# A change to a kernel

A Trainium2 kernel in raw Bass. Each change is traced through the code before it is run; then its result is given, and at the end why.

## The inputs

From the reference program:

~~~python
D_MODEL = 1024
BATCH = 1
SEQ = 512
DEPTH = 2
EPS = 1e-6
RWKV_HEADS = 8
RWKV_HEAD_DIM = 64
RWKV_DIM = RWKV_HEADS * RWKV_HEAD_DIM
DECAY_LORA = 64
AAA_LORA = 64
GATE_LORA = 160
RWKV_IN = 3 * RWKV_DIM + DECAY_LORA + AAA_LORA + GATE_LORA
GN_EPS = 64e-5
MLA_HEADS = 4
MLA_NOPE = 64
MLA_ROPE = 32
MLA_QK = MLA_NOPE + MLA_ROPE
MLA_V = 64
MLA_DIM = MLA_HEADS * MLA_V
Q_LORA = 192
KV_LORA = 128
MLA_IN = Q_LORA + KV_LORA + MLA_ROPE
ROPE_THETA = 10000.0
Q_BLOCK = 128
GMLP_GROUPS = 4
GMLP_GROUP_DIM = 64
GMLP_DIM = GMLP_GROUPS * GMLP_GROUP_DIM
CHUNK = 128
GMLP_IN = 2 * GMLP_DIM
N_IN = RWKV_IN + MLA_IN + GMLP_IN
D_MIX = RWKV_DIM + MLA_DIM + GMLP_DIM
MEM_TOKENS = 256
MEM_HEADS = 4
MEM_HEAD_DIM = 64
MEM_DIM = MEM_HEADS * MEM_HEAD_DIM
N_GROUPS = 4
EXPERTS_PER_GROUP = 8
N_EXPERTS = N_GROUPS * EXPERTS_PER_GROUP
TOP_K = 2
D_EXPERT = 512
MOE_BLOCK = 128
kernel_name = 'hybrid_rwkv7_mla_gmlp_memxattn_hmoe'
~~~

The reference program's inputs, by name, type and shape:

~~~text
x: float32 [1, 512, 1024]
mem: float32 [1, 256, 1024]
positions: int32 [1, 512]
norm_mix_g: float32 [2, 1024]
w_in: float32 [2, 1024, 2688]
shift_mu: float32 [2, 1824]
rwkv_w0: float32 [2, 512]
rwkv_w_up: float32 [2, 64, 512]
rwkv_a0: float32 [2, 512]
rwkv_a_up: float32 [2, 64, 512]
rwkv_g_up: float32 [2, 160, 512]
rwkv_k_k: float32 [2, 512]
rwkv_k_a: float32 [2, 512]
rwkv_r_k: float32 [2, 8, 64]
rwkv_ln_g: float32 [2, 512]
rwkv_ln_b: float32 [2, 512]
mla_q_norm_g: float32 [2, 192]
mla_w_uq: float32 [2, 192, 384]
mla_kv_norm_g: float32 [2, 128]
mla_w_ukv: float32 [2, 128, 512]
mla_q_g: float32 [2, 96]
mla_k_g: float32 [2, 96]
gmlp_v_norm_g: float32 [2, 256]
gmlp_ws: float32 [2, 4, 128, 128]
gmlp_b: float32 [2, 4, 128]
w_out: float32 [2, 1024, 1024]
mem_norm_g: float32 [1024]
mem_w_kv: float32 [1024, 512]
mem_k_g: float32 [64]
norm_mem_g: float32 [2, 1024]
mem_w_q: float32 [2, 1024, 256]
mem_q_g: float32 [2, 64]
mem_w_o: float32 [2, 256, 1024]
norm_ffn_g: float32 [2, 1024]
moe_w_group: float32 [2, 1024, 4]
moe_b_group: float32 [2, 4]
moe_w_expert: float32 [2, 1024, 32]
moe_b_expert: float32 [2, 32]
moe_w1: float32 [2, 32, 1024, 512]
moe_w3: float32 [2, 32, 1024, 512]
moe_w2: float32 [2, 32, 512, 1024]
~~~

## The kernel

This version passes the check below. Parts that the changes do not touch are left out, as marked.

~~~python
import numpy as np
import concourse.bass as bass
from concourse import mybir
from contextlib import ExitStack
F32 = mybir.dt.float32
I32 = mybir.dt.int32
ALU = mybir.AluOpType
ACT = mybir.ActivationFunctionType
AX = mybir.AxisListType.X
P = 128
DEPTH, SEQ, D = 2, 512, 1024
NT = SEQ // P
KD = D // P
MEM = 256
RC = 4
RH, RN = 8, 64
HEADS = 4
QK, NOPE, HALF = 96, 64, 16
NG, NE, EPG = 4, 32, 8
DE = 512
HM = DE // P
CAP = 64
# ... lines 23 to 44 left out
        self.sem, self.n = sem, 0
    def on(self, eng):
        def step(ins):
            self.n += 1
            ins.then_inc(self.sem, 1)
            eng.wait_ge(self.sem, self.n)
        return step
def build(nc, xT_d, memT_d, pos_d, inv_d, colp_d, memcol_d, w_in_d, lora_d, gup_d, gup2_d, wuq_d, wukv_d, wsT_d,
          gb_d, w_out_d, wkv_d, wm_d, wr_d, br_d, we_d, out_d):
    ctx = ExitStack()
    with ctx:
        ys_d = nc.dram_tensor("expert_rows", (NE * CAP, D), F32, kind="Internal").ap()
        def sb(name, shape, dt=F32):
            return ctx.enter_context(nc.sbuf_tensor(name, shape, dt))
        stage = []
        held = [ExitStack()]
        def sem(name):
            stage.append(held[0].enter_context(nc.semaphore(name)))
            return stage[-1]
# ... lines 64 to 81 left out
        B = [ctx.enter_context(nc.psum_tensor(f"bank{i}", [P, 512], F32)) for i in range(8)]
        xT = sb("xT", [P, KD, SEQ])
        hT = sb("hT", [P, KD, SEQ])
        ring = sb("ring", [P, 6, 4096])
        arena = sb("arena", [P, 10880])
        ident = sb("ident", [P, P])
        ones_mean = sb("ones_mean", [P, P])
        ones = sb("ones", [P, P])
        head_sum = sb("head_sum", [P, P])
        head_mean = sb("head_mean", [P, P])
# ... lines 92 to 99 stand in the diff
        slot0 = sb("slot0", [P, NE])
        epsc = sb("epsc", [P, 3])
# ... lines 102 to 108 left out
        wr = sb("wr", [P, KD, NG + NE])
        brb = sb("brb", [P, NG + NE])
# ... lines 111 to 115 left out
        small = sb("small", [P, 640])
        smalli = sb("smalli", [P, 64], I32)
        rT = arena[:, 0:2048].rearrange("p (c t) -> p c t", c=RC)
        kT = arena[:, 2048:4096].rearrange("p (c t) -> p c t", c=RC)
# ... lines 120 to 128 left out
        def ring_view(unit, first, n):
            return ring[:, unit, first:first + n]
# ... lines 131 to 147 left out
        vch, ach, gch = Chain(s_vc), Chain(s_ac), Chain(s_gp)
# ... lines 149 to 152 left out
        with nc.Block() as block:
# ... lines 154 to 163 left out
            def _(eng):
                g = gch.on(eng)
                def fill(t, v):
                    g(eng.memset(t, v))
                def keep(t, pattern, base, cm, op, other):
                    g(eng.affine_select(out=t, in_=t, compare_op=op, fill=other, base=base, pattern=pattern,
                                        channel_multiplier=cm))
# ... lines 171 to 182 left out
                keep(mask4[:, 1, :], [[1, P]], 0, -1, ALU.is_gt, 0.0)
                keep(mask4[:, 2, :], [[1, P]], 0, -1, ALU.is_ge, 0.0)
# ... lines 185 to 199 stand in the diff
                        fill(head_pick[64 * e:64 * e + 64, c, 2 * c + e:2 * c + e + 1], 1.0)
                fill(scan_keep[:, :], 1.0)
# ... lines 202 to 299 left out
        vch, ach, gch = Chain(s_vc), Chain(s_ac), Chain(s_gp)
        s_par = layer_sem("params_loaded")
        s_sq, s_sqd = layer_sem("squares"), layer_sem("squares_summed")
        s_rt, s_h = layer_sem("norm_root"), layer_sem("h_ready")
# ... lines 304 to 307 left out
        s_e = [layer_sem(f"expert_weights{u}") for u in range(6)]
        with nc.Fori(0, DEPTH) as layer:
# ... lines 310 to 409 left out
            with nc.Block() as block:
# ... lines 411 to 580 left out
                def _(eng):
# ... lines 582 to 625 left out
                    for i in range(NT):
# ... lines 627 to 631 left out
                        last.then_inc(s_pj, 1)
# ... lines 633 to 643 stand in the diff
            Stmp = ring_view(4, 1024, 256).rearrange("p (c t) -> p c t", c=RC)
            STb = [ap.rearrange("p (c t) -> p c t", c=RC) for ap in (ring_view(4, 3328, 512), h_flat[:, 3072:3584])]
            s_bz, s_wb, s_kv = sem("state_blocks_zeroed"), sem("tril_ak_v"), sem("state_kv")
# ... lines 647 to 665 stand in the diff
                    def outputs(n):
                        s, tok = n % 2, slice(n * P, (n + 1) * P)
                        for c in range(RC):
# ... lines 669 to 672 left out
                            for m, Z in ((3, fours(Vt[s])), (2, fours(flat(Um)))):
                                for e in range(2):
                                    rows = slice(64 * e, 64 * e + 64)
                                    last = nc.tensor.matmul(B[6 + s][rows, o], Z[:, c, rows],
                                                            big[s][:, 2 * c + e, m, :], start=n == 0 and m == 3,
# ... lines 678 to 684 stand in the diff
                            for q, src in enumerate((vT, BT, kT)):
# ... lines 686 to 746 stand in the diff
                                                        Vt[s][:, h * 64:(h + 1) * 64], start=True, stop=True)
                            last.then_inc(s_wb, 1)
                        for s in range(2):
                            n = n0 + s
                            tok = slice(n * P, (n + 1) * P)
                            eng.wait_ge(s_xa, levels + 20 + 2 * (s + 1))
                            if n:
                                eng.wait_ge(s_stc, n)
# ... lines 755 to 776 left out
                            if n < NT - 1:
                                for h in range(RH):
                                    rows = slice(64 * (h % 2), 64 * (h % 2) + 64)
# ... lines 780 to 783 left out
                        outputs(n0 + 1)
                @block.gpsimd
# ... lines 786 to 807 stand in the diff
                        for s in range(2):
                            n = n0 + s
                            eng.wait_ge(s_u, n + 1)
                            eng.activation(flat(Um), B[2][:, :], ACT.Copy).then_inc(s_uc, 1)
                            if s:
                                eng.wait_ge(s_y, n)
                                eng.activation(rT[:, :, (n - 1) * P:n * P], fours(B[6][:, :]),
                                               ACT.Copy).then_inc(s_yc, 1)
                        eng.wait_ge(s_y, n0 + 2)
                        eng.activation(rT[:, :, (n0 + 1) * P:(n0 + 2) * P], fours(B[7][:, :]),
                                       ACT.Copy).then_inc(s_yc, 1)
                @block.vector
                def _(eng):
                    v = vch.on(eng)
                    k = 0
# ... lines 823 to 862 stand in the diff
                                eng.wait_ge(s_w, n)
                                eng.wait_ge(s_wbc, n + 1)
# ... lines 865 to 876 left out
                            for e in range(2):
                                rows = slice(64 * e, 64 * e + 64)
# ... lines 879 to 1400 left out
            GE = 4
            GS = GE * CAP
            selg = [arena[:, 4096 + 1024 * z:5120 + 1024 * z].rearrange("p (i s) -> p i s", i=NT) for z in range(2)]
            xgg = [hT[:, 4 * z:4 * z + 4, :].rearrange("p c t -> p (c t)").rearrange("p (k s) -> p k s", k=KD)
# ... lines 1405 to 1407 left out
            hid = [arena[:, 7680 + 256 * u:7936 + 256 * u].rearrange("p (m s) -> p m s", m=HM) for u in range(2)]
# ... lines 1409 to 1414 stand in the diff
                                    for z in range(5)]
            rankm = arena[:, 10512:10656].rearrange("p (e i) -> p e i", i=NT)
            rank = arena[:, 10656:10784].rearrange("p (i n) -> p i n", i=NT)
            gmax, gsum, m1, m2, ratio, gate1, gate2, idx, slot = [small[:, 4 * z:4 * z + 4] for z in range(9)]
            eg, goh, gt = [small[:, 64 + 16 * z:80 + 16 * z].rearrange("p (i n) -> p i n", i=NT) for z in range(3)]
            gates = em
            cntf = small[:, 128:160]
# ... lines 1422 to 1430 stand in the diff
            s_sel, s_g, s_ua = sem("selection"), sem("gathered"), sem("up_half_done")
            s_xg, s_mu, s_hr, s_th = sem("tokens_ready"), sem("up_done"), sem("up_copied"), sem("up_flipped")
# ... lines 1433 to 1435 left out
            def bc(ap, n):
                return ap.unsqueeze(2).to_broadcast([P, NT, n])
            def row(ap, n):
                return ap.unsqueeze(1).to_broadcast([P, NT, n])
            with nc.Block() as block:
                @block.sync
                def _(eng):
                    for j in range(3):
                        load_unit(eng, 1, j, 1, s_e[3 + j])
# ... lines 1445 to 1458 stand in the diff
                            kk = 4 * (z % 2) + k
# ... lines 1460 to 1472 left out
                    last.then_inc(s_rk, 1)
# ... lines 1474 to 1479 stand in the diff
                                       ACT.Copy).then_inc(s_htc, 1)
# ... lines 1481 to 1485 left out
                def _(eng):
# ... lines 1487 to 1493 stand in the diff
                        v(eng.tensor_tensor(out, src, bc(best, n), ALU.is_ge))
# ... lines 1495 to 1500 left out
                    eng.sem_inc(s_gd, 1)
# ... lines 1502 to 1509 left out
                    eng.sem_inc(s_rt2, 1)
                    v(eng.tensor_tensor(ratio, m2, m1, ALU.subtract))
                    eng.sem_inc(s_ed, 1)
# ... lines 1513 to 1519 left out
                    v(eng.tensor_scalar(tmp, M, 1e5, -1e5, ALU.mult, ALU.add))
# ... lines 1521 to 1556 stand in the diff
                        last = nc.tensor.matmul(B[0][CAP * half:CAP * half + CAP, :], sel0[:, i, :],
# ... lines 1558 to 1577 left out
            def pe_up_half(u, x, half, bank):
                for k in range(4 * half, 4 * half + 4):
                    for j in range(2):
                        last = nc.tensor.matmul(bank[CAP * j:CAP * j + CAP, :], x[:, k, :], up_w(u, j, k),
                                                start=k == 0, stop=k == KD - 1)
                return last
# ... lines 1584 to 1604 left out
            with nc.Block() as block:
                @block.sync
                def _(eng):
                    eng.sem_inc(s_yo[0], 32)
                    eng.sem_inc(s_yo[1], 32)
                    def turn(g, u, more):
                        z = u % 2
                        if more:
                            eng.wait_ge(s_ua, GE * g + (u + 1))
                            load_unit(eng, z, 0, GE * g + (u + 2), s_e[3 * z])
                            eng.wait_ge(s_mu, GE * g + (u + 1))
                            load_unit(eng, z, 1, GE * g + (u + 2), s_e[3 * z + 1])
                            eng.wait_ge(s_dn, GE * g + (u + 1))
                            load_unit(eng, z, 2, GE * g + (u + 2), s_e[3 * z + 2])
                        eng.wait_ge(s_ys, GE * g + (u + 3))
                        store_rows(eng, z, GE * g + u)
# ... lines 1621 to 1625 left out
                    for z in range(2):
# ... lines 1627 to 1648 stand in the diff
                            if u >= 2:
                                eng.wait_ge(s_xg, GE * g + (GE + u - 1))
                            pe_gather_k(1 - z, 2 * u, b_gather[u % 2])
                        eng.wait_ge(s_hr, GE * g + (u + 1))
                        pe_flip(b_flip[w], hr[w]).then_inc(s_th, 1)
                        if more:
                            pe_gather_k(1 - z, 2 * u + 1, b_gather[u % 2]).then_inc(s_g, 1)
                        eng.wait_ge(s_e[3 * w + 2], 32 * g + 16 * (u // 2 + 1))
# ... lines 1657 to 1669 stand in the diff
                        w = u % 2
                        eng.wait_ge(s_mu, GE * g + (u + 1))
                        eng.activation(hr[w], b_up[w][:, :], ACT.Copy).then_inc(s_hr, 1)
                        eng.wait_ge(s_th, GE * g + (u + 1))
                        eng.activation(sg[w], up_half(b_flip[w], 0), ACT.Silu).then_inc(s_sg, 1)
# ... lines 1675 to 1679 left out
                def _(eng):
                    eng.sem_inc(s_ys, 2)
                    select(eng, 0, rankm[:, 0:GE, :]).then_inc(s_sel, 1)
                    select(eng, 1, rankm[:, GE:2 * GE, :]).then_inc(s_sel, 1)
# ... lines 1684 to 1689 stand in the diff
                        eng.wait_ge(s_yo[w], 64 * g + 32 * (u // 2 + 1))
                        eng.tensor_copy(ysb[w], b_down[w][:, :]).then_inc(s_ys, 1)
                    def turn(g, z, u, more):
                        w = u % 2
                        eng.wait_ge(s_sg, GE * g + (u + 1))
                        eng.tensor_tensor(hid[w], sg[w], up_half(b_flip[w], 1), ALU.mult).then_inc(s_hd, 1)
                        if more:
                            eng.wait_ge(s_g, GE * g + (GE + u + 1))
                            eng.tensor_copy(xg_out(1 - z, u), b_gather[u % 2][:, :]).then_inc(s_xg, 1)
                            if u == 0:
                                select(eng, z, rankm[:, bass.ds(GE * (g + 2), GE), :]).then_inc(s_sel, 1)
                        rows_out(g, u)
# ... lines 1702 to 1742 left out
                                                 stop=True).then_inc(o_sem["add"], 1)
# ... lines 1744 to 1773 left out
                                eng.wait_ge(o_sem["add"], k + 1)
# ... lines 1775 to 1825 left out
    L = DEPTH
# ... lines 1827 to 1847 left out
    wr = np.concatenate([i["moe_w_group"], i["moe_w_expert"]], 2).reshape(L, 8, P, NG + NE).transpose(0, 2, 1, 3)
# ... lines 1849 to 1887 left out
~~~

## The check

Each version is built for the chip and then run in the instruction-level simulator with its race detector on. The run must end, and the outputs must be finite and agree with the reference within bounds. A version can fail by a data race, a semaphore race, a deadlock, NaN or inf, wrong values, a read of memory that it has not written, or a refusal by the build. The simulator fills memory that was never written with NaN and refuses most reads of bytes that still belong to an earlier tile.

## Change 1, to the kernel above

~~~diff
--- before.py
+++ after.py
@@ -92,8 +92,9 @@
         before = sb("before", [P, P])
         mask4 = sb("mask4", [P, 4, P])
         causal = sb("causal", [P, P])
-        pair1 = sb("pair1", [P, P])
-        lvl = sb("lvl", [P, 6, 64])
+        pair = sb("pair", [P, 32])
+        eye = sb("eye", [P, 64])
+        lvl = sb("lvl", [P, 5, 32])
         scan_keep = sb("scan_keep", [P, SEQ])
         head_pick = sb("head_pick", [P, RC, 32])
         slot_iota = sb("slot_iota", [P, SEQ])
@@ -185,15 +186,20 @@
                 keep(mask4[:, 3, :], [[1, P]], 0, -1, ALU.is_ge, 0.0)
                 fill(causal[:, :], 0.0)
                 keep(causal[:, :], [[-1, P]], 0, 1, ALU.is_ge, -BIG)
-                fill(pair1[:, :], 0.0)
-                v = pair1[:, :].rearrange("p (a b) -> p a b", b=2)[:, :, 0]
-                keep(v, [[-2, 64]], -1, 1, ALU.not_equal, 1.0)
-                fill(lvl[:, :, :], 1.0)
-                for L in range(6):
+                wide = arena[:, 0:384].rearrange("p (l t) -> p l t", l=6)
+                fill(wide[:, 5, :], 0.0)
+                keep(wide[:, 5, :], [[-2, 64]], -1, 1, ALU.not_equal, 1.0)
+                fill(wide[:, 0:5, :], 1.0)
+                for L in range(5):
                     b = 2 << L
-                    v = lvl[:, L, :].rearrange("p (a j) -> p a j", j=b)
+                    v = wide[:, L, :].rearrange("p (a j) -> p a j", j=b)
                     keep(v, [[-2 * b, 64 // b], [0, b]], 0, 1, ALU.is_ge, 0.0)
                     keep(v, [[2 * b, 64 // b], [0, b]], b, -1, ALU.is_gt, 0.0)
+                for R in (slice(0, 64), slice(64, P)):
+                    odd = slice(R.start // 2, R.stop // 2)
+                    g(eng.tensor_copy(lvl[R, :, :], wide[R, 0:5, odd]))
+                    g(eng.tensor_copy(pair[R, :], wide[R, 5, odd]))
+                    g(eng.tensor_copy(eye[R, :], ident[R, R]))
                 fill(head_pick[:, :, :], 0.0)
                 for c in range(RC):
                     for e in range(2):
@@ -633,11 +639,13 @@
                         if n in between:
                             between[n]()
             big = [ring[:, n, :].rearrange("p (h m t) -> p h m t", h=RH, m=4) for n in range(2)]
-            XL = [ring_view(2, 1024 * n, 1024).rearrange("p (h t) -> p h t", h=RH) for n in range(2)]
-            XU = [ring_view(2, 2048 + 1024 * n, 1024).rearrange("p (h t) -> p h t", h=RH) for n in range(2)]
+            XU = [ring_view(2, 1024 * n, 1024).rearrange("p (h t) -> p h t", h=RH) for n in range(2)]
+            XUc = ring_view(2, 2048, 1024).rearrange("p (h t) -> p h t", h=2 * RH)
+            XLc = ring_view(2, 3072, 1024).rearrange("p (h t) -> p h t", h=2 * RH)
             h_flat = hT[:, :, :].rearrange("p k t -> p (k t)")
             Vt, Bt, Kt = [[h_flat[:, 512 * (3 * n + q):512 * (3 * n + q) + 512] for n in range(2)] for q in range(3)]
-            T1 = [ring_view(4, 1280 + 1024 * n, 1024).rearrange("p (h t) -> p h t", h=RH) for n in range(2)]
+            T1c = ring_view(4, 1280, 512).rearrange("p (h t) -> p h t", h=2 * RH)
+            T1j = ring_view(4, 1792, 1024).rearrange("p (h t) -> p h t", h=2 * RH)
             Wm = [ap.rearrange("p (h t) -> p h t", h=RH) for ap in (ring_view(4, 0, 512), h_flat[:, 3584:4096])]
             Um = ring_view(4, 512, 512).rearrange("p (h t) -> p h t", h=RH)
             ST = ring_view(5, 0, 256).rearrange("p (c t) -> p c t", c=RC)
@@ -647,19 +655,36 @@
             s_wbc = sem("tril_ak_v_copied")
             s_tr, s_tc = sem("chunk_transposed"), sem("chunk_copied")
             s_g4, s_gm = sem("products_done"), sem("products_masked")
+            s_a0, s_am = sem("a_products_done"), sem("a_products_kept")
+            s_xi, s_xz = sem("inverse_start_by_pool"), sem("inverse_zeroed")
             s_x0, s_xt, s_xc = sem("inverse_start"), sem("inverse_flipped"), sem("inverse_flip_copied")
-            s_xd = sem("inverse_flipped_by_dve")
+            s_xd, s_xe = sem("inverse_flipped_by_dve"), sem("inverse_diagonal_copied")
             s_t1, s_tm, s_u1, s_xa = sem("level_a"), sem("level_a_masked"), sem("level_b"), sem("level_added")
             s_w, s_wc, s_u, s_uc = sem("w_done"), sem("w_copied"), sem("u_done"), sem("u_copied")
             s_y, s_yc, s_st, s_stc = sem("y_done"), sem("y_copied"), sem("state_done"), sem("state_kept")
-            def odd4(ap, L):
+            HALVES = (slice(0, 64), slice(64, P))
+            def odd(ap, L):
                 return ap.rearrange("p h (a two j) -> p h a two j", two=2, j=2 << L)[:, :, :, 1, :]
+            def odd1(ap, L):
+                return ap.rearrange("p (a two j) -> p a two j", two=2, j=2 << L)[:, :, 1, :]
+            def packed(ap, L):
+                return ap.rearrange("p (h a j) -> p h a j", h=4, j=2 << L)
+            def packed1(ap, L):
+                return ap.rearrange("p (a j) -> p a j", j=2 << L)
             def four(ap):
                 return ap.rearrange("p (h t) -> p h t", h=4)
             def quarter(ap, q):
-                return ap[q // 2][:, 4 * (q % 2):4 * (q % 2) + 4, :]
-            def level_rows(L):
-                return slice(0, 64) if L == 5 else slice(0, P)
+                return ap[:, 4 * q:4 * q + 4, :]
+            def start_block(eng, step, s):
+                for R in HALVES:
+                    step(eng.tensor_tensor(even(XLc[R, RH * s:RH * s + RH, :]), even(big[s][R, :, 0, R]),
+                                           pair[R, :].unsqueeze(1).to_broadcast([64, RH, 32]), ALU.mult))
+                x = even(XLc[:, RH * s:RH * s + RH, :])
+                return eng.tensor_tensor(x, x, even1(eye[:, :]).unsqueeze(1).to_broadcast([P, RH, 32]), ALU.add)
+            def even(ap):
+                return ap.rearrange("p h (a two) -> p h a two", two=2)[:, :, :, 0]
+            def even1(ap):
+                return ap.rearrange("p (a two) -> p a two", two=2)[:, :, 0]
             with nc.Block() as block:
                 @block.tensor
                 def _(eng):
@@ -678,7 +703,34 @@
                                                             stop=m == 2)
                         last.then_inc(s_y, 1)
                     for n0 in (0, 2):
-                        flips, turned, levels = 8 * (n0 // 2), 16 * (n0 // 2), 24 * (n0 // 2)
+                        flips, turned, levels = 4 * (n0 // 2), 16 * (n0 // 2), 24 * (n0 // 2)
+                        if n0:
+                            eng.wait_ge(s_wbc, 2)
+                            eng.wait_ge(s_stc, 2)
+                        for s in range(2):
+                            n = n0 + s
+                            tok = slice(n * P, (n + 1) * P)
+                            for c in range(RC):
+                                g = RH * n + 2 * c
+                                if g >= 8 and g % 4 == 0:
+                                    eng.wait_ge(s_am, g // 4 - 1)
+                                for e in range(2):
+                                    rows = slice(64 * e, 64 * e + 64)
+                                    o = ((g + e) % 4) * P
+                                    last = nc.tensor.matmul(B[(g // 4) % 2][:, o:o + P], AT[rows, c, tok],
+                                                            BT[rows, c, tok], start=True, stop=True)
+                                if c % 2:
+                                    last.then_inc(s_a0, 1)
+                                if g >= 4:
+                                    eng.wait_ge(s_gm, g - 2)
+                                for m, (lt, rt) in enumerate(((kT, AT), (BT, rT), (kT, rT))):
+                                    for e in range(2):
+                                        rows = slice(64 * e, 64 * e + 64)
+                                        last = nc.tensor.matmul(B[2 + (g + e) % 4][:, m * P:(m + 1) * P],
+                                                                lt[rows, c, tok], rt[rows, c, tok], start=True,
+                                                                stop=True)
+                                last.then_inc(s_g4, 1)
+                        eng.wait_ge(s_am, 2 * n0 + 4)
                         for s in range(2):
                             n = n0 + s
                             tok = slice(n * P, (n + 1) * P)
@@ -686,61 +738,57 @@
                                 i = 3 * n + q
                                 if i >= 2:
                                     eng.wait_ge(s_tc, i - 1)
-                                if n0 and q == 0 and s == 0:
-                                    eng.wait_ge(s_wbc, 2)
-                                    eng.wait_ge(s_stc, 2)
                                 for c in range(RC):
                                     last = nc.tensor.transpose(B[i % 2][:, c * P:(c + 1) * P], src[:, c, tok],
                                                                ident[:, :])
                                 last.then_inc(s_tr, 1)
-                            for h in range(RH):
-                                g = RH * n + h
-                                rows = slice(64 * (h % 2), 64 * (h % 2) + 64)
-                                if g >= 4:
-                                    eng.wait_ge(s_gm, g - 3)
-                                bank = B[2 + g % 4]
-                                a_, b_ = AT[rows, h // 2, tok], BT[rows, h // 2, tok]
-                                k_, r_ = kT[rows, h // 2, tok], rT[rows, h // 2, tok]
-                                for m, (lt, rt) in enumerate(((a_, b_), (k_, a_), (b_, r_), (k_, r_))):
-                                    last = nc.tensor.matmul(bank[:, m * P:(m + 1) * P], lt, rt, start=True, stop=True)
-                                last.then_inc(s_g4, 1)
-                        eng.wait_ge(s_x0, n0 + 2)
+                        eng.wait_ge(s_tc, 3 * n0 + 6)
+                        eng.wait_ge(s_gm, RH * n0 + 2 * RH)
                         if n0:
                             eng.wait_ge(s_yc, 2)
-                        for q in range(4):
-                            for h in range(4):
-                                last = nc.tensor.transpose(B[4 + (q + 2) % 4][:, h * P:(h + 1) * P],
-                                                           quarter(XL, q)[:, h, :], ident[:, :])
-                            last.then_inc(s_xt, 1)
-                        eng.wait_ge(s_tc, 3 * n0 + 6)
-                        for L in range(6):
-                            m = level_rows(L)
+                        for L in range(5):
                             for q in range(4):
                                 if L:
                                     eng.wait_ge(s_xa, levels + 4 * (L - 1) + q + 1)
-                                if L == 5:
-                                    for h in range(4):
-                                        last = nc.tensor.transpose(B[4 + q][:, h * P:(h + 1) * P],
-                                                                   quarter(XU, q)[:, h, :], ident[:, :])
-                                    last.then_inc(s_xt, 1)
-                                if L == 0:
-                                    eng.wait_ge(s_xc, flips + q + 1)
-                                for h in range(4):
-                                    last = nc.tensor.matmul(B[q][m, h * P:(h + 1) * P],
-                                                            big[q // 2][:, 4 * (q % 2) + h, 0, m],
-                                                            quarter(XU, q)[:, h, :], start=True, stop=True)
+                                else:
+                                    eng.wait_ge(s_x0, n0 + q // 2 + 1)
+                                for i in range(4):
+                                    for R in HALVES:
+                                        last = nc.tensor.matmul(packed1(B[q][R, i * 32:(i + 1) * 32], L),
+                                                                big[q // 2][R, 4 * (q % 2) + i, 0, R],
+                                                                odd1(XUc[R, 4 * q + i, :], L), start=True, stop=True)
                                 last.then_inc(s_t1, 1)
                             for q in range(4):
                                 eng.wait_ge(s_tm, levels + 4 * L + q + 1)
-                                if 1 <= L <= 4:
+                                if L:
                                     eng.wait_ge(s_xd, turned + 4 * (L - 1) + q + 1)
-                                else:
-                                    eng.wait_ge(s_xc, flips + 4 + (q + 1 if L else 0))
-                                for h in range(4):
-                                    last = nc.tensor.matmul(B[4 + q][m, h * P:(h + 1) * P],
-                                                            quarter(XL, q)[m, h, m],
-                                                            quarter(T1, q)[m, h, :], start=True, stop=True)
+                                for i in range(4):
+                                    for R in HALVES:
+                                        last = nc.tensor.matmul(B[4 + q][R, i * 32:(i + 1) * 32], XLc[R, 4 * q + i, :],
+                                                                T1c[R, 4 * q + i, :], start=True, stop=True)
                                 last.then_inc(s_u1, 1)
+                        for q in range(4):
+                            s = q // 2
+                            eng.wait_ge(s_xa, levels + 16 + q + 1)
+                            eng.wait_ge(s_xe, n0 + s + 1)
+                            for i in range(4):
+                                last = nc.tensor.transpose(B[4 + q][0:64, i * 64:(i + 1) * 64],
+                                                           XU[s][0:64, 4 * (q % 2) + i, 0:64], ident[0:64, 0:64])
+                            last.then_inc(s_xt, 1)
+                            for i in range(4):
+                                last = nc.tensor.matmul(B[q][0:64, i * 64:(i + 1) * 64],
+                                                        big[s][64:128, 4 * (q % 2) + i, 0, 0:64],
+                                                        XU[s][64:128, 4 * (q % 2) + i, 64:128], start=True, stop=True)
+                            last.then_inc(s_t1, 1)
+                        for q in range(4):
+                            eng.wait_ge(s_tm, levels + 20 + q + 1)
+                            eng.wait_ge(s_xc, flips + q + 1)
+                            for i in range(4):
+                                last = nc.tensor.matmul(B[4 + q][0:64, i * 64:(i + 1) * 64], XLc[0:64, 4 * q + i, :],
+                                                        T1j[0:64, 4 * q + i, :], start=True, stop=True)
+                            last.then_inc(s_u1, 1)
+                        if n0 == 0:
+                            eng.wait_ge(s_xz, 1)
                         for s in range(2):
                             for h in range(RH):
                                 last = nc.tensor.matmul(B[s][:, h * 64:(h + 1) * 64], big[s][:, h, 1, :],
@@ -786,22 +834,43 @@
                 def _(eng):
                     eng.memset(STb[0], 0.0).then_inc(s_bz, 1)
                     eng.memset(STb[1], 0.0).then_inc(s_bz, 1)
+                    g = gch.on(eng)
+                    for n0 in (0, 2):
+                        if n0:
+                            eng.wait_ge(s_xa, 24)
+                        for R in HALVES:
+                            g(eng.tensor_copy(XLc[R, :, :].rearrange("p h (a two) -> p h a two", two=2)[:, :, :, 1],
+                                              eye[R, :].rearrange("p (a two) -> p a two", two=2)[:, :, 1]
+                                              .unsqueeze(1).to_broadcast([64, 2 * RH, 32])))
+                        eng.wait_ge(s_am, 2 * n0 + 2)
+                        start_block(eng, g, 0).then_inc(s_xi, 1)
+                        if n0 == 0:
+                            eng.memset(XU[0][64:128, :, 0:64], 0.0)
+                            eng.memset(XU[1][64:128, :, 0:64], 0.0).then_inc(s_xz, 1)
                 @block.scalar
                 def _(eng):
                     for n0 in (0, 2):
                         if n0:
                             eng.wait_ge(s_y, n0)
+                        for G in range(2 * n0, 2 * n0 + 4):
+                            eng.wait_ge(s_a0, G + 1)
+                            o = 4 * (G % 2)
+                            eng.activation(big[G // 2 % 2][:, o:o + 4, 0, :], four(B[G % 2][:, :]),
+                                           ACT.Copy).then_inc(s_am, 1)
                         for i in range(3 * n0, 3 * n0 + 6):
                             dst = (Vt, Bt, Kt)[i % 3][(i // 3) % 2]
                             eng.wait_ge(s_tr, i + 1)
                             eng.activation(dst, B[i % 2][:, :], ACT.Copy).then_inc(s_tc, 1)
+                        for s in range(2):
+                            eng.wait_ge(s_xa, 24 * (n0 // 2) + 12 + 2 * (s + 1))
+                            for R in HALVES:
+                                last = eng.activation(XU[s][R, :, R.start:R.start + 32],
+                                                      XUc[R, RH * s:RH * s + RH, 0:32], ACT.Copy)
+                            last.then_inc(s_xe, 1)
                         for q in range(4):
-                            eng.wait_ge(s_xt, 4 * n0 + q + 1)
-                            eng.activation(quarter(XU, q), four(B[4 + (q + 2) % 4][:, :]),
+                            eng.wait_ge(s_xt, 2 * n0 + q + 1)
+                            eng.activation(quarter(XLc, q)[0:64], four(B[4 + q][0:64, 0:256]),
                                            ACT.Copy).then_inc(s_xc, 1)
-                        for q in range(4):
-                            eng.wait_ge(s_xt, 4 * n0 + 4 + q + 1)
-                            eng.activation(quarter(XL, q), four(B[4 + q][:, :]), ACT.Copy).then_inc(s_xc, 1)
                         for s in range(2):
                             eng.wait_ge(s_wb, n0 + s + 1)
                             eng.activation(flat(Wm[s]), B[s][:, :], ACT.Copy).then_inc(s_wbc, 1)
@@ -823,40 +892,57 @@
                     for n0 in (0, 2):
                         if n0:
                             eng.wait_ge(s_y, n0)
+                        def start_flip(s):
+                            return eng.transpose(XUc[:, RH * s:RH * s + RH, :].rearrange("p h t -> p (h t)"),
+                                                 XLc[:, RH * s:RH * s + RH, :].rearrange("p h t -> p (h t)"))
                         for s in range(2):
                             n = n0 + s
                             for h in range(RH):
                                 g = RH * n + h
-                                eng.wait_ge(s_g4, g + 1)
-                                eng.tensor_tensor(big[s][:, h, :, :],
-                                                  B[2 + g % 4][:, :].rearrange("p (m t) -> p m t", m=4),
-                                                  mask4[:, :, :], ALU.mult).then_inc(s_gm, 1)
-                            eng.wait_ge(s_gm, RH * (n + 1))
-                            v(eng.tensor_tensor(XL[s], big[s][:, :, 0, :],
-                                                pair1[:, :].unsqueeze(1).to_broadcast([P, RH, P]), ALU.mult))
-                            eng.tensor_tensor(XL[s], XL[s], ident[:, :].unsqueeze(1).to_broadcast([P, RH, P]),
-                                              ALU.add).then_inc(s_x0, 1)
+                                eng.wait_ge(s_g4, g // 2 + 1)
+                                eng.tensor_tensor(big[s][:, h, 1:4, :],
+                                                  B[2 + g % 4][:, 0:3 * P].rearrange("p (m t) -> p m t", m=3),
+                                                  mask4[:, 1:4, :], ALU.mult).then_inc(s_gm, 1)
+                                if s and h == 5:
+                                    eng.wait_ge(s_xi, n0 // 2 + 1)
+                                    start_flip(0).then_inc(s_x0, 1)
+                        eng.wait_ge(s_am, 2 * n0 + 4)
+                        v(start_block(eng, v, 1))
+                        start_flip(1).then_inc(s_x0, 1)
                         def turn_blocks(q):
                             eng.wait_ge(s_xa, k - 3 + q)
-                            eng.transpose(quarter(XL, q).rearrange("p h t -> p (h t)"),
-                                          quarter(XU, q).rearrange("p h t -> p (h t)")).then_inc(s_xd, 1)
-                        for L in range(6):
-                            m = level_rows(L)
-                            shape = [m.stop, 4, 32 >> L, 2 << L]
+                            eng.transpose(quarter(XLc, q).rearrange("p h t -> p (h t)"),
+                                          quarter(XUc, q).rearrange("p h t -> p (h t)")).then_inc(s_xd, 1)
+                        for L in range(5):
                             for q in range(4):
                                 k += 1
                                 eng.wait_ge(s_t1, k)
-                                eng.tensor_tensor(odd4(quarter(T1, q)[m], L), odd4(four(B[q][m, :]), L),
-                                                  lvl[m, L, :].rearrange("p (a j) -> p a j", j=2 << L)
-                                                  .unsqueeze(1).to_broadcast(shape), ALU.mult).then_inc(s_tm, 1)
+                                eng.tensor_tensor(quarter(T1c, q), four(B[q][:, 0:P]),
+                                                  lvl[:, L, :].unsqueeze(1).to_broadcast([P, 4, 32]),
+                                                  ALU.mult).then_inc(s_tm, 1)
                             for q in range(4):
                                 eng.wait_ge(s_u1, k - 3 + q)
-                                x = odd4(quarter(XU, q)[m], L)
-                                eng.tensor_tensor(x, odd4(four(B[4 + q][m, :]), L), x, ALU.add).then_inc(s_xa, 1)
-                                if L < 4 and q:
-                                    turn_blocks(q - 1)
+                                if L < 4:
+                                    x = odd(quarter(XUc, q), L)
+                                    eng.tensor_tensor(x, packed(B[4 + q][:, 0:P], L), x, ALU.add).then_inc(s_xa, 1)
+                                    if q:
+                                        turn_blocks(q - 1)
+                                    continue
+                                for R in HALVES:
+                                    last = eng.tensor_tensor(
+                                        XU[q // 2][R, 4 * (q % 2):4 * (q % 2) + 4, R.start + 32:R.stop],
+                                        four(B[4 + q][R, 0:P]), quarter(XUc, q)[R, :, 32:64], ALU.add)
+                                last.then_inc(s_xa, 1)
                             if L < 4:
                                 turn_blocks(3)
+                        for q in range(4):
+                            k += 1
+                            eng.wait_ge(s_t1, k)
+                            eng.tensor_copy(quarter(T1j, q)[0:64], four(B[q][0:64, 0:256])).then_inc(s_tm, 1)
+                        for q in range(4):
+                            eng.wait_ge(s_u1, k - 3 + q)
+                            eng.tensor_copy(XU[q // 2][0:64, 4 * (q % 2):4 * (q % 2) + 4, 64:128],
+                                            four(B[4 + q][0:64, 0:256])).then_inc(s_xa, 1)
                         for s in range(2):
                             n = n0 + s
                             if n:
@@ -1409,6 +1495,7 @@
             ysb = [arena[:, 8192 + 512 * u:8704 + 512 * u] for u in range(2)]
             sel0 = arena[:, 4096:4352].rearrange("p (i s) -> p i s", i=NT)
             xr0 = arena[:, 9216:9728]
+            lgT = arena[0:36, 9216:9728]
             xg0, spread = hT[:, 0, :], hT[:, 1, :]
             lg = arena[:, 9728:9872].rearrange("p (i n) -> p i n", i=NT)
             em, oh1, oh2, M, tmp = [arena[:, 9872 + 128 * z:10000 + 128 * z].rearrange("p (i n) -> p i n", i=NT)
@@ -1422,9 +1509,10 @@
             slots_i = [smalli[:, 4 * k:4 * k + 4] for k in range(2)]
             MORE = 2 * SEQ // CAP
             more_e, more_b, more_n = smalli[0:1, 16:16 + MORE], smalli[0:1, 32:32 + MORE], smalli[0:1, 48:49]
-            more_x, more_cum = cntf[0:1, :], small[0:1, 160:192]
+            more_x, more_cum, more_c = cntf[0:1, :], small[0:1, 160:192], small[0:1, 224:256]
             more_f, more_s = small[0:1, 192:192 + MORE], small[0:1, 208:208 + MORE]
-            more_t = arena[0:1, 4096:4096 + MORE * NE].rearrange("p (j e) -> p j e", e=NE)
+            more_t = arena[0:1, 9216:9216 + MORE * NE].rearrange("p (j e) -> p j e", e=NE)
+            s_lt, s_ltc = sem("logits_by_expert"), sem("logits_copied")
             s_lg, s_ht, s_htc = sem("logits"), sem("h_flipped"), sem("h_token_major")
             s_gd, s_ge2, s_rt2, s_rk = sem("group_logits"), sem("group_exps"), sem("chosen"), sem("ranks")
             s_ed, s_ee = sem("expert_difference"), sem("expert_ratio")
@@ -1445,14 +1533,17 @@
                 @block.tensor
                 def _(eng):
                     norm_spread(eng, 2)
-                    for i in range(NT):
-                        for k in range(KD):
-                            if i == 0:
-                                eng.wait_ge(s_h, 2 * KD + k + 1)
-                            last = nc.tensor.matmul(B[0][:, i * 36:(i + 1) * 36], hT[:, k, i * P:(i + 1) * P],
-                                                    wr[:, k, :], start=k == 0, stop=k == KD - 1)
-                    last.then_inc(s_lg, 1)
+                    for k in range(KD):
+                        eng.wait_ge(s_h, 2 * KD + k + 1)
+                        last = nc.tensor.matmul(B[0][0:36, :], wr[:, k, :], hT[:, k, :], start=k == 0, stop=k == KD - 1)
+                    last.then_inc(s_lt, 1)
                     for z in range(2 * NT):
+                        if z == 2:
+                            eng.wait_ge(s_ltc, 1)
+                            for i in range(NT):
+                                last = nc.tensor.transpose(B[7][:, i * 36:(i + 1) * 36], lgT[:, i * P:(i + 1) * P],
+                                                           ident[0:36, 0:36])
+                            last.then_inc(s_lg, 1)
                         if z >= 4:
                             eng.wait_ge(s_htc, z - 3)
                         for k in range(4):
@@ -1474,6 +1565,8 @@
                 @block.scalar
                 def _(eng):
                     norm_root(eng, 2)
+                    eng.wait_ge(s_lt, 1)
+                    eng.activation(lgT, B[0][0:36, :], ACT.Copy).then_inc(s_ltc, 1)
                     for z in range(2 * NT):
                         eng.wait_ge(s_ht, z + 1)
                         eng.activation(htok[:, z // 2, 512 * (z % 2):512 * (z % 2) + 512], B[3 + z % 4][:, :],
@@ -1487,7 +1580,7 @@
                     v = vch.on(eng)
                     norm_scale(eng, 2, "g_ffn")
                     eng.wait_ge(s_lg, 1)
-                    v(eng.tensor_tensor(lg, B[0][:, 0:144].rearrange("p (i n) -> p i n", i=NT), row(brb[:, :], 36),
+                    v(eng.tensor_tensor(lg, B[7][:, 0:144].rearrange("p (i n) -> p i n", i=NT), row(brb[:, :], 36),
                                         ALU.add))
                     def first_max(src, n, best, out, t):
                         v(eng.tensor_reduce(best, src, AX, ALU.max))
@@ -1521,36 +1614,7 @@
                     v(eng.tensor_copy(rank, B[1][:, 0:128].rearrange("p (i n) -> p i n", i=NT)))
                     v(eng.tensor_tensor(rankm[:, 0:NE, :].rearrange("p e i -> p i e"), rank, tmp, ALU.add))
                     v(eng.memset(rankm[:, NE:NE + GE, :], -1e5))
-                    v(eng.tensor_tensor(gates, oh1, bc(gate1, NE), ALU.mult))
-                    v(eng.tensor_tensor(tmp, oh2, bc(gate2, NE), ALU.mult))
-                    v(eng.tensor_tensor(gates, gates, tmp, ALU.add))
-                    for k, (oh, gate) in enumerate(((oh1, gate1), (oh2, gate2))):
-                        v(eng.tensor_tensor(tmp, rank, oh, ALU.mult))
-                        v(eng.tensor_reduce(slot, tmp, AX, ALU.add))
-                        v(eng.tensor_scalar(idx, slot, float(CAP), None, ALU.is_lt))
-                        v(eng.tensor_tensor(gate, gate, idx, ALU.mult))
-                        v(eng.tensor_tensor(tmp, oh, row(slot0[:, :], NE), ALU.mult))
-                        v(eng.tensor_reduce(idx, tmp, AX, ALU.add))
-                        v(eng.scalar_tensor_tensor(out=slot, in0=slot, scalar=float(CAP - 1), in1=idx,
-                                                   op0=ALU.min, op1=ALU.add))
-                        v(eng.tensor_copy(slots_i[k], slot))
-                    v(eng.memset(more_x, 0.0))
-                    for b in range(1, SEQ // CAP):
-                        v(eng.scalar_tensor_tensor(out=more_x, in0=B[2][0:1, 0:NE], scalar=float(b * CAP), in1=more_x,
-                                                   op0=ALU.is_gt, op1=ALU.add))
-                    v(eng.tensor_tensor_scan(more_cum, scan_keep[0:1, 1:1 + NE], more_x, 0.0, ALU.mult, ALU.add))
-                    v(eng.tensor_copy(more_n, more_cum[:, NE - 1:NE]))
-                    v(eng.tensor_tensor(more_t, slot_iota[0:1, 0:MORE].unsqueeze(2).to_broadcast([1, MORE, NE]),
-                                        more_cum.unsqueeze(1).to_broadcast([1, MORE, NE]), ALU.is_ge))
-                    v(eng.tensor_reduce(more_f, more_t, AX, ALU.add))
-                    v(eng.tensor_scalar(more_f, more_f, float(NE - 1), None, ALU.min))
-                    v(eng.tensor_copy(more_e, more_f))
-                    v(eng.tensor_tensor(more_t, more_t, more_x.unsqueeze(1).to_broadcast([1, MORE, NE]), ALU.mult))
-                    v(eng.tensor_reduce(more_s, more_t, AX, ALU.add))
-                    v(eng.scalar_tensor_tensor(out=more_f, in0=more_s, scalar=-1.0, in1=slot_iota[0:1, 1:1 + MORE],
-                                               op0=ALU.mult, op1=ALU.add))
-                    v(eng.tensor_scalar(more_f, more_f, float(SEQ // CAP - 1), None, ALU.min))
-                    v(eng.tensor_copy(more_b, more_f))
+                    v(eng.tensor_copy(more_c, B[2][0:1, 0:NE]))
             def pe_gather0():
                 for i in range(NT):
                     for half in range(2):
@@ -1627,22 +1691,24 @@
                         eng.wait_ge(s_yo[z], 32 * (NE // 2 + 1))
                 @block.tensor
                 def _(eng):
-                    eng.wait_ge(s_sel, 1)
-                    for part in range(GE):
+                    def gather_part(part):
                         if part >= 2:
                             eng.wait_ge(s_xg, part - 1)
                         for k in (2 * part, 2 * part + 1):
                             last = pe_gather_k(0, k, b_gather[part % 2])
                         last.then_inc(s_g, 1)
-                    def turn(g, z, u, more):
+                    def tokens(z, u):
+                        return xgg[z][:, :, CAP * u:CAP * u + CAP]
+                    def first_half(g, z, u):
                         w = u % 2
-                        x = xgg[z][:, :, CAP * u:CAP * u + CAP]
+                        eng.wait_ge(s_e[3 * w], 32 * g + 16 * (u // 2 + 1))
+                        pe_up_half(w, tokens(z, u), 0, b_up[w]).then_inc(s_ua, 1)
+                    def turn(g, z, u, more, last):
+                        w = u % 2
                         if u == 0:
                             eng.wait_ge(s_xg, GE * g + GE)
-                        eng.wait_ge(s_e[3 * w], 32 * g + 16 * (u // 2 + 1))
-                        pe_up_half(w, x, 0, b_up[w]).then_inc(s_ua, 1)
                         eng.wait_ge(s_e[3 * w + 1], 32 * g + 16 * (u // 2 + 1))
-                        pe_up_half(w, x, 1, b_up[w]).then_inc(s_mu, 1)
+                        pe_up_half(w, tokens(z, u), 1, b_up[w]).then_inc(s_mu, 1)
                         if more:
                             if u == 0:
                                 eng.wait_ge(s_sel, g + 2)
@@ -1657,13 +1723,25 @@
                         eng.wait_ge(s_ys, GE * g + (u + 1))
                         eng.wait_ge(s_hd, GE * g + (u + 1))
                         pe_down(w, b_down[w]).then_inc(s_dn, 1)
+                        if u < GE - 1:
+                            first_half(g, z, u + 1)
+                        elif not last:
+                            eng.wait_ge(s_xg, GE * g + 2 * GE)
+                            first_half(g + 1, 1 - z, 0)
+                    eng.wait_ge(s_sel, 1)
+                    gather_part(0)
+                    gather_part(1)
+                    eng.wait_ge(s_xg, 2)
+                    first_half(0, 0, 0)
+                    gather_part(2)
+                    gather_part(3)
                     with eng.Fori(0, GROUPS // 2 - 1) as gg:
                         for z in range(2):
                             for u in range(GE):
-                                turn(2 * gg + z, z, u, True)
+                                turn(2 * gg + z, z, u, True, False)
                     for z in range(2):
                         for u in range(GE):
-                            turn(GROUPS - 2 + z, z, u, z == 0)
+                            turn(GROUPS - 2 + z, z, u, z == 0, z == 1)
                 @block.scalar
                 def _(eng):
                     def turn(g, u):
@@ -1684,6 +1762,37 @@
                     for part in range(GE):
                         eng.wait_ge(s_g, part + 1)
                         eng.tensor_copy(xg_out(0, part), b_gather[part % 2][:, :]).then_inc(s_xg, 1)
+                    v = vch.on(eng)
+                    v(eng.tensor_tensor(gates, oh1, bc(gate1, NE), ALU.mult))
+                    v(eng.tensor_tensor(tmp, oh2, bc(gate2, NE), ALU.mult))
+                    v(eng.tensor_tensor(gates, gates, tmp, ALU.add))
+                    for k, (oh, gate) in enumerate(((oh1, gate1), (oh2, gate2))):
+                        v(eng.tensor_tensor(tmp, rank, oh, ALU.mult))
+                        v(eng.tensor_reduce(slot, tmp, AX, ALU.add))
+                        v(eng.tensor_scalar(idx, slot, float(CAP), None, ALU.is_lt))
+                        v(eng.tensor_tensor(gate, gate, idx, ALU.mult))
+                        v(eng.tensor_tensor(tmp, oh, row(slot0[:, :], NE), ALU.mult))
+                        v(eng.tensor_reduce(idx, tmp, AX, ALU.add))
+                        v(eng.scalar_tensor_tensor(out=slot, in0=slot, scalar=float(CAP - 1), in1=idx,
+                                                   op0=ALU.min, op1=ALU.add))
+                        v(eng.tensor_copy(slots_i[k], slot))
+                    v(eng.memset(more_x, 0.0))
+                    for b in range(1, SEQ // CAP):
+                        v(eng.scalar_tensor_tensor(out=more_x, in0=more_c, scalar=float(b * CAP), in1=more_x,
+                                                   op0=ALU.is_gt, op1=ALU.add))
+                    v(eng.tensor_tensor_scan(more_cum, scan_keep[0:1, 1:1 + NE], more_x, 0.0, ALU.mult, ALU.add))
+                    v(eng.tensor_copy(more_n, more_cum[:, NE - 1:NE]))
+                    v(eng.tensor_tensor(more_t, slot_iota[0:1, 0:MORE].unsqueeze(2).to_broadcast([1, MORE, NE]),
+                                        more_cum.unsqueeze(1).to_broadcast([1, MORE, NE]), ALU.is_ge))
+                    v(eng.tensor_reduce(more_f, more_t, AX, ALU.add))
+                    v(eng.tensor_scalar(more_f, more_f, float(NE - 1), None, ALU.min))
+                    v(eng.tensor_copy(more_e, more_f))
+                    v(eng.tensor_tensor(more_t, more_t, more_x.unsqueeze(1).to_broadcast([1, MORE, NE]), ALU.mult))
+                    v(eng.tensor_reduce(more_s, more_t, AX, ALU.add))
+                    v(eng.scalar_tensor_tensor(out=more_f, in0=more_s, scalar=-1.0, in1=slot_iota[0:1, 1:1 + MORE],
+                                               op0=ALU.mult, op1=ALU.add))
+                    v(eng.tensor_scalar(more_f, more_f, float(SEQ // CAP - 1), None, ALU.min))
+                    v(eng.tensor_copy(more_b, more_f))
                     def rows_out(g, u):
                         w = u % 2
                         eng.wait_ge(s_dn, GE * g + (u + 1))
~~~

### Trace

1. Hunks in order.
 - Constants: `pair1`, old `lvl` become `pair` [P,32], `eye` [P,64], `lvl` [P,5,32].
 - Setup Pool: masks are built in `wide` = arena 0:384, then copied by halves.
 - Views: `XU`, `XUc`, `XLc` in ring unit 2; `T1c`, `T1j` in unit 4.
 - Semaphores `s_a0, s_am, s_xi, s_xz, s_xe`; helpers.
 - PE: A products in banks 0/1, the other three in 2..5, five packed levels, a join.
 - Pool: starts block 0, zeroes half of `XU`. Scalar: copies A, diagonals, flips. Vector: products 1:4, flips, levels, join.
 - Router: `lgT` (arena 9216), `more_c`, `more_t` moved, logits turned through bank 7.
 - Expert block: slot and overflow arithmetic moved in; `first_half` issued one expert early.

2. Masks. `[[-2, 64]]`, base -1, puts 1 at p = 2a+1. Slice `odd` is 0:32 for rows 0:64 and 32:64 for the rest, so `pair[p,a]` is 1 at local p = 2a+1. Level L=4: b=32, a=0 keeps rows 0..31, a=1 keeps rows 64..95; halves take one each. Packed odd columns match. The Pool ops are chained by `g`. Other arena use in setup is left out.

3. Space. Unit 2: `XU` 0:2048, `XUc` 2048:3072 (16x64), `XLc` 3072:4096. Unit 4: `Wm` 0:512, `Um` 512:1024, `Stmp` 1024:1280, `T1c` 1280:1792 (16x32), `T1j` 1792:2816, `STb` from 3328. Disjoint. SBUF shrinks.

4. Products. At n=0, g = 0,2,4,6; A columns `((g + e) % 4) * P` are 0,128,256,384 of bank `(g // 4) % 2`. At g=8 the wait is `s_am >= 1`, the copy of G=0 from bank 0; at g=12, 2; at g=16, 3. The others use bank `2+(g+e)%4`; at g=4 the wait is `s_gm >= 2`, heads 0 and 1 read; at g=16, 14, heads 12 and 13. Vector head g waits `s_g4 >= g//2+1`, matching one increment per c.

5. Do the two A matmuls of one c collide? e=0 uses rows 0:64, e=1 rows 64:128, both into all partitions of one bank. The Trainium skill's PSUM page says different row tiles writing one bank and quadrant at once raise an error on silicon. Both belong to one engine's stream, and the skill's TensorE page gives program-order start and end for matmuls. Whether the check models overlap inside this engine is not printed. This remains the largest open risk. The level matmuls put each row half into its own quadrants, so they do not have this form.

6. Is unmasked A harmful? Scalar copies it raw into `big[...,0,:]`. The start multiplies by `pair`; each level multiplies by `lvl`; the join uses `big[s][64:128, ..., 0, 0:64]`, wholly below the diagonal. In a level, odd columns of `XUc` have nonzero rows only in the odd block, so the retained rows use only A21. Algebra holds.

7. Start. Pool writes odd columns of all 16 heads, waits `s_am >= 2` (G=0,1 are `big[0]`), fills even columns, increments `s_xi`. Vector waits `s_xi` at s=1, h=5, flips block 0, finishes, waits `s_am >= 4`, fills s=1 even columns and flips. Does h=5 deadlock? PE needs at most `s_gm >= 12` at g=14, reached at g=11, before h=5. Closed. On n0=2 Pool waits `s_xa >= 24`, after the last join read of `XLc`; `s_am >= 6` covers G=4,5.

8. The 32x32 transpose acts in place per block; before L=4 every nonzero lies in a diagonal 32 block of `XUc`, so it is a true flip there.

9. Levels. Counts per n0: `s_t1`, `s_tm`, `s_u1`, `s_xa` 20+4=24; `s_xd` 16; `s_xt`, `s_xc` 4. Constants 24, 16, 4 and `2 * n0` agree. L=0 waits `s_x0 >= n0+q//2+1`. L=2, q=1 waits `s_xa >= 6` and later `s_xd >= 6`, the level-1 flip of q=1. L=4 out is 32 columns, j=32, a=1 on both sides. Vector reads `B[q][:, 0:P]`, fully written by both halves. `turn_blocks(q)` waits on its own add, hence after the PE read of `XLc`. `XUc` reads by later adds follow those waits.

10. Bank entry at L=0: `s_tc >= 3*n0+6` frees 0/1, `s_gm >= 16` or 32 frees 2..5, `s_yc >= 2` frees 6/7 on the second pass. Old W and state waits moved to the top of n0=2, before the first new write.

11. Join. Scalar copies columns 0:32 of each diagonal after `s_xa >= 14` and 16, that is L=3; vector writes columns 32:64 at L=4. PE waits `s_xa` 17+q and `s_xe`. It flips 64x64 into `B[4+q]`, multiplies A21 with XU22 into `B[q]`, then uses `XLc[0:64]` after `s_xc`. Copy replaces add-to-zero. The lower-left quarter is zeroed by Pool and awaited through `s_xz`; nothing printed rewrites it before n0=2. No NaN source is left. The first of the two memsets has no increment; the GPSIMD queue is strict FIFO and each core does its share in turn, so the second's completion covers it. The scalar pair before `s_xe` is likewise FIFO.

12. WAR on the second pass: scalar and vector wait `s_y >= 2`, after PE has read both `big` and `XU`. `XUc` reads by scalar precede `s_xe`, then PE, then `s_y`.

13. Pool's `gch` inside the layer loop depends on how `s_gp` is cleared each layer; the clearing lines are left out, while `vch` is rebuilt beside it.

14. Router. `B[0][0:36, :]` = `wr` by `hT`, 512 columns, one bank. Scalar copies to `lgT`, `s_ltc`; PE at z=2 transposes 36x128 four times into bank 7, columns 0:144. Scalar does this before its `s_ht` copies, so PE z=0,1 do not block it. The transposes write bank 7 only after all `s_h`. Htok banks are 3..6.

15. Moved arithmetic. Bank 2 is saved in `more_c` = small 224:256, beyond `more_s` 208:224. `more_t` spans 9216:9728 (16x32), past `ysb` ending at 9216; `lg` begins at 9728. `gates`, `oh1`, `tmp`, `rank` lie above. Results are needed after the block as far as printed.

16. Experts. `first_half(0,0,0)` needs k 0..3, supplied by parts 0 and 1, awaited by `s_xg >= 2`. Early half for u+1 writes the other `b_up`; the `s_hr` wait for u implies u-1 was copied. At u=3 the wait is `s_xg >= 4g+8`; vector issues that before `rows_out`, from gathers PE has already issued. Load waits: expert 4 gives `s_e[0] = 48 = 32+16`, issued by sync at u=2 after `s_ua >= 3`. The last group sets `last` true, so no extra half. No cycle.

17. Weighing: all printed counts, views and waits close. The riskiest new access is the pair of A matmuls in one bank from two row tiles, closed for the check only by TensorE's program order; next is `XUc`/`XLc` sharing, closed by `s_xi`, `s_xd` and `s_xc`. The forecast is a pass.

Verdict before the run: it passes the check (chance of passing: 76 in 100).

### Result

The version failed with a data race.

~~~text
PsumBankConflict: PSUM bank conflict (core 0): PE WRITE(bank0) and the earlier PE WRITE(bank0) both use PSUM bank 0, partitions 0-31, and nothing orders them: the earlier instruction is PE instruction #267 and engine PE is only synchronized with PE instructions through #266. PSUM collision: two Tensor Engine matmuls from different row tiles (stationary operands at SBUF partitions 0 and 64, tiling mode 64x128) write the same PSUM bank quadrant (partitions 0-127 and 0-127) without ordering. The PE array runs different row tiles of one tiling mode concurrently; on trn2 this is NRT error 1004 (PSUM_COLLISION) at 4 or more fp32 columns per matmul and silently wrong sums at 1-2 columns.
Prior Instruction I-1081 :  PE Matmult out=[dt.float32@bank0_set:[[512, 128], [1, 128]]] in=[dt.float32@ring_set+22528:[[24576, 64], [1, 128]], dt.float32@ring_set+12288:[[24576, 64], [1, 128]]] start_tensor_calc=True stop_tensor_calc=True tile_size=(64, 128) tile_position=(0, 0) 
Current Instruction I-1082 :  PE Matmult out=[dt.float32@bank0_set+128:[[512, 128], [1, 128]]] in=[dt.float32@ring_set+1595392:[[24576, 64], [1, 128]], dt.float32@ring_set+1585152:[[24576, 64], [1, 128]]] start_tensor_calc=True stop_tensor_calc=True tile_size=(64, 128) tile_position=(64, 0) 
~~~

## Trying a fix

Step 5 named this risk and dismissed it. At n=0, c=0, `B[(g // 4) % 2][:, o:o + P]` sends I-1081, position (0, 0), and I-1082, position (64, 0), to bank 0, 512 bytes apart. Program order does not order row tiles. Each row tile needs its own bank, and each copy must follow that split.

~~~diff
--- before.py
+++ after.py
@@ -713,13 +713,12 @@
                             for c in range(RC):
                                 g = RH * n + 2 * c
-                                if g >= 8 and g % 4 == 0:
-                                    eng.wait_ge(s_am, g // 4 - 1)
                                 for e in range(2):
                                     rows = slice(64 * e, 64 * e + 64)
-                                    o = ((g + e) % 4) * P
-                                    last = nc.tensor.matmul(B[(g // 4) % 2][:, o:o + P], AT[rows, c, tok],
+                                    if n and c == 0:
+                                        eng.wait_ge(s_am, 2 * n - 1 + e)
+                                    last = nc.tensor.matmul(B[e][:, c * P:(c + 1) * P], AT[rows, c, tok],
                                                             BT[rows, c, tok], start=True, stop=True)
-                                if c % 2:
-                                    last.then_inc(s_a0, 1)
+                                    if c == RC - 1:
+                                        last.then_inc(s_a0, 1)
                                 if g >= 4:
                                     eng.wait_ge(s_gm, g - 2)
@@ -855,6 +854,6 @@
                         for G in range(2 * n0, 2 * n0 + 4):
                             eng.wait_ge(s_a0, G + 1)
-                            o = 4 * (G % 2)
-                            eng.activation(big[G // 2 % 2][:, o:o + 4, 0, :], four(B[G % 2][:, :]),
+                            heads = big[G // 2 % 2][:, :, 0, :].rearrange("p (c two) t -> p c two t", two=2)
+                            eng.activation(heads[:, :, G % 2, :], four(B[G % 2][:, :]),
                                            ACT.Copy).then_inc(s_am, 1)
                         for i in range(3 * n0, 3 * n0 + 6):
~~~

Bank 0 now holds only even heads from rows 0:64, bank 1 only odd heads from rows 64:128. G = 2n+e still gives two `s_a0` and two `s_am` increments per chunk, so waits for 2 * n0 + 2 and 2 * n0 + 4 keep their meaning. Reuse waits for `s_am` 1 and 2 at n=1, whose producers are already issued. The other products use separate banks; level halves use separate quadrants. The main risk is a later fault that the stop hid. No space is added. Chance of passing: 77 in 100.

The patched version failed with a data race.

~~~text
RaceCondition: Serialization hazard (Pool instruction with Q7 core 4 writing SBUF partitions 64-79 then Pool instruction with Q7 core 0 writing SBUF partitions 64-79): the earlier instruction is Pool instruction #76 and engine Pool is only synchronized with Pool instructions through #75 when the current instruction issues; two Q7 cores both reading, or both writing, the same 16 SBUF partitions at the same time can corrupt data and hang the Pool engine (seen on trn2 hardware). Make the Pool engine wait for the earlier instruction's completion before it issues the current one.
Earlier instruction:
I-2405 :  PL TensorTensor wait:S[pool_order_l]>=10 out=[dt.float32@ring_set+11264:[[24576, 128], [2, 256]]] in=[dt.float32@ring_set+11264:[[24576, 128], [2, 256]], dt.float32@eye_set:[[64, 128], [0, 8], [2, 32]]] op=AluOpType.add  update:S[inverse_start_by_pool]++1
Current instruction:
[cut]
~~~

### A second try, on top of the first

The bank 0 fault is gone; a second one that it hid now shows. I-2405, Pool instruction #76, is the unchained add that ends `start_block(eng, g, 0)`: it covers 128 partitions, so core 4 writes 64-79. It increments `s_xi`, but Pool does not wait for that; Pool is synchronized only through #75. The current instruction is cut from the message. By the code it is `eng.memset(XU[0][64:128, :, 0:64], 0.0)`: it starts at partition 64, so core 0 writes 64-79 while core 4 may still be in the add. The change's bare `.then_inc(s_xi, 1)` followed by that memset sets it off. A repair must make Pool wait for the add: 1 in the first pass, 2 in the second. The other printed half-partition copies are chained by `g`; the second memset uses the same cores and partitions as the first.

~~~diff
--- before.py
+++ after.py
@@ -844,4 +844,5 @@
                         eng.wait_ge(s_am, 2 * n0 + 2)
                         start_block(eng, g, 0).then_inc(s_xi, 1)
+                        eng.wait_ge(s_xi, n0 // 2 + 1)
                         if n0 == 0:
                             eng.memset(XU[0][64:128, :, 0:64], 0.0)
~~~

The wait holds the first memset until the add has finished on every core, so cores 0 and 4 cannot both write partitions 64-79. Its counts, 1 and 2, match the one increment per pass, made by Pool itself just before, so no cycle arises; `s_xz` still follows both memsets. The second pass starts after `s_xa` reaches 24, hence after `s_xz`. What remains is a fault in later code, such as the router or the early expert halves, that the two stops hid. Chance of passing: 77 in 100.

The patched version passed the check.

The run confirms the patched version as a whole; no run tested the Pool wait alone, and the patched version was not run on a chip. Both faults are cured. Given up are A's change of bank halfway through a chunk and Pool's overlap of add and memset. "Dismissed it" belongs to step 17; step 5 kept it open. "hence after `s_xz`" is false: `s_xa` reaches 24 without that wait. The reported fault needs only the first pass's wait: in the second pass no printed Pool instruction of this block follows the add, so the count of 2 does no harm but is not a must.

## Why change 1 failed

The deciding rule is in the first message and the Trainium skill's PSUM page: different row tiles of one tiling mode need ordering before they write one bank and quadrant. Before the change, `bank = B[2 + g % 4]` gave each head its own bank, and `s_gm` guarded its reuse.

The second rule is in the second message and agrees with the skill's GPSIMD page: nothing synchronises the Q7 cores between consecutive Pool instructions. A core's partitions are counted from the operand's start partition, so a full-height operation followed by one on the upper half gives the same partitions to two cores. Pool must wait for the first to complete. The printed Pool lines of this block had no such pair before the change, only the two `STb` memsets.

A chip would be harmed by the first fault: the skill measured error 1004 at four or more fp32 columns, and these matmuls have 128. This kernel on a chip: not run.

The trace in hindsight. Step 5 found the exact pair and kept it as the largest open risk, yet set TensorE's program order against it; step 17 then closed it on that ground and forecast a pass. That closure took "program-order start and end" for absence of overlap. The Trainium skill's TensorE page states that order together with concurrent row tiles, and the PSUM rule cited in step 5 asks for synchronization between such writes.

The printed contrast was available. The removed `bank = B[2 + g % 4]` chose the bank by head, so bank parity followed the row tile. The new `B[2 + (g + e) % 4]` keeps that, because `g` is even. Only the A products lost it.

Step 11 compared the two Pool memsets with each other. Both start at partition 64, so its per-core argument holds for that pair, and the patched version passed with the first still without an increment. It did not compare the first memset with the add before it, which starts at partition 0. Step 7 followed `s_xi` to Vector and did not ask whether Pool itself waited for it. Step 1's "half of `XU`" is also wrong: Pool zeroes rows 64:128, columns 0:64, a quarter, as step 11 has it; neither fault turns on this.

To carry over. When K=64 matmuls are packed into shared PSUM banks, list row tile, bank and output quadrants for each pair with no wait between them: two row tiles of one tiling mode on one bank and quadrant need separate banks, separate quadrants, a wait or an explicit drain, since TensorE program order and disjoint columns do not keep them apart. For Pool instructions with no completion wait between them, list the start partitions too: where they differ and the partitions overlap, put a completion wait between them.
